# A change to a kernel

A Trainium2 kernel in raw Bass. Each change is traced through the code before it is run; then its result is given, and at the end why.

## The inputs

From the reference program:

~~~python
D_MODEL = 1024
BATCH = 1
SEQ = 512
DEPTH = 2
N_META = 16
D_MIX = D_MODEL
LRU_WIDTH = D_MIX // 2
LRU_HEADS = 8
LRU_HEAD_DIM = LRU_WIDTH // LRU_HEADS
CONV_WIDTH = 4
LRU_C = 8.0
MLA_HEADS = 8
QK_NOPE = 64
QK_ROPE = 32
V_DIM = (D_MIX - LRU_WIDTH) // MLA_HEADS
Q_LORA = 3 * D_MODEL // 8
KV_LORA = D_MODEL // 4
IN_COLS = 2 * LRU_WIDTH + Q_LORA + KV_LORA + QK_ROPE
D_FF = 11 * D_MODEL // 4
ROPE_THETA = 10000.0
Q_BLOCK = 128
EPS = 1e-6
kernel_name = 'hymba_rglru_mla_macaron_sandwich'
~~~

The reference program's inputs, by name, type and shape:

~~~text
x: float32 [1, 512, 1024]
meta_tokens: float32 [16, 1024]
ffn1_pre_g: float32 [2, 1024]
ffn1_w_gate: float32 [2, 1024, 2816]
ffn1_w_up: float32 [2, 1024, 2816]
ffn1_w_down: float32 [2, 2816, 1024]
ffn1_post_g: float32 [2, 1024]
mix_pre_g: float32 [2, 1024]
w_in: float32 [2, 1024, 1696]
lru_conv_w: float32 [2, 4, 512]
lru_conv_b: float32 [2, 512]
lru_w_a: float32 [2, 8, 64, 64]
lru_b_a: float32 [2, 512]
lru_w_x: float32 [2, 8, 64, 64]
lru_b_x: float32 [2, 512]
lru_lambda: float32 [2, 512]
mla_q_norm_g: float32 [2, 384]
mla_w_uq: float32 [2, 384, 768]
mla_kv_norm_g: float32 [2, 256]
mla_w_ukv: float32 [2, 256, 1024]
lru_out_g: float32 [2, 512]
mla_out_g: float32 [2, 512]
w_out: float32 [2, 1024, 1024]
mix_post_g: float32 [2, 1024]
ffn2_pre_g: float32 [2, 1024]
ffn2_w_gate: float32 [2, 1024, 2816]
ffn2_w_up: float32 [2, 1024, 2816]
ffn2_w_down: float32 [2, 2816, 1024]
ffn2_post_g: float32 [2, 1024]
~~~

## The kernel

This version passes the check below. Parts that the changes do not touch are left out, as marked.

~~~python
from contextlib import ExitStack
import numpy as np
import concourse.bass as bass
from concourse import mybir
F32 = mybir.dt.float32
F32R = mybir.dt.float32r
BF16 = mybir.dt.bfloat16
ALU = mybir.AluOpType
ACT = mybir.ActivationFunctionType
AX = mybir.AxisListType
P = 128
EPS = 1e-6
LRU_C = 8.0
N_META = 16
SEQ = 512
T = N_META + SEQ
HALF = T // 2
D = 1024
DC = D // P
CONV = 4
W = 512
WC = W // P
HEADS = 8
NOPE = 64
ROPE = 32
VD = 64
QL = 384
QC = QL // P
KVL = 256
KVC = KVL // P
ROPE_THETA = 10000.0
RING = 4
MASKED = -1e30
PARAMS = [
    ("ffn1_pre_g", DC), ("ffn1_post_g", DC), ("mix_pre_g", DC), ("mix_post_g", DC),
    ("ffn2_pre_g", DC), ("ffn2_post_g", DC), ("lru_conv_w", CONV * WC), ("lru_conv_b", WC),
    ("lru_b_a", WC), ("lru_b_x", WC), ("lru_lambda", WC), ("mla_q_norm_g", QC),
    ("mla_kv_norm_g", KVC), ("lru_out_g", WC), ("mla_out_g", WC),
]
PCOL = {}
NPAR = 0
for _name, _n in PARAMS:
    PCOL[_name] = NPAR
    NPAR += _n
C_ID, C_ONE, C_SEL, C_MASK, C_EPS, C_LNS, NCONST = 0, P, 2 * P, 3 * P, 4 * P, 4 * P + 1, 4 * P + 2
S_XR, S_CQ, S_GATE, S_CKV, S_KR, S_GR, S_V, S_K, S_Q, S_OUT = 0, 4, 7, 8, 10, 11, 15, 16, 17, 21
MIX_TILES = [DC] * 7 + [2 * WC] + [DC] * 7 + [KVC * 4] + [4 * KVC] + [2 * QC] * 4 + [DC] * DC
EXP_TANH_TABLES, LN_EXP_TABLES, SILU_TABLES = 0, 6, 18
WARM_UP = 72
LO_PARTS = 4
ACT_ORDER = {
    0: {(0, 0): [("hi", 0)], (0, 3): [("hi", 1)], (0, 8): [("hi", 2)], (1, 1): [("hi", 3)],
        (1, 4): [("pre", 0)]},
    2: {(0, 1): [("out", 6)], (0, 2): [("hi", 0)], (0, 4): [("hi", 1)], (0, 8): [("hi", 2), ("out", 7)],
        (1, 1): [("hi", 3)], (1, 3): [("pre", 0)]},
    3: {(-1, 6): [("hi", 0)], (0, 0): [("out", 5)], (0, 3): [("out", 6)], (0, 4): [("hi", 1)],
        (0, 7): [("out", 7)], (0, 8): [("hi", 2)], (1, 1): [("hi", 3)], (1, 3): [("pre", 0)]},
}
POOL_ORDER = {0: {(0, 1): (0,), (0, 3): (1,), (0, 6): (2,), (1, 3): (3,)},
              2: {(0, 3): (0,), (0, 5): (1,), (0, 6): (2,), (1, 3): (3,)},
              3: {(0, 1): (0,), (0, 4): (1,), (0, 7): (2,), (1, 3): (3,)}}
def build_program(nc, a, out, depth, d_ff):
    FC = d_ff // P
    FH = FC // 2
    MAXT = max(FH, DC)
    NB = 3 * depth
    assert FC % 2 == 0 and FC >= 6
    tiles = []
    slot0 = []
    for b in range(NB):
        slot0.append(len(tiles))
        tiles += MIX_TILES if b % 3 == 1 else [DC] * (2 * FC) + [FH] * (2 * DC)
    NSLOT = len(tiles)
    MIX_UNITS = dict(xr=WC, cq=QC, gate=2 * WC, ckv=KVC, statq=1, kr=1, statkv=1, gr=WC, sel=1,
                     v=3, k=4, qa=HEADS // 2, statl=1, qb=HEADS // 2, tr=WC, out=DC)
    U = {}
    n = 0
    for b in range(NB):
        U[b, "post"] = U[b, "pre"] = n
        n += 1
        parts = MIX_UNITS if b % 3 == 1 else dict(gu=2 * FC, out=DC)
        for name, k in parts.items():
            U[b, name] = n
            n += k
    U[NB, "post"] = n
    def trimmed(b):
        return b >= NB - 2
    def unit_q(b, hd):
        return U[b, "qa"] + hd if hd < HEADS // 2 else U[b, "qb"] + hd - HEADS // 2
    def pair_of(u):
        return u % 4
    def free_for(u):
        return u // 4 + 1
    def read_out(u):
        return u // 4 + 2
    def slot_used(n):
        return n + 1 + RING
    split = [3 if b % 3 == 1 else 2 for b in range(NB)]
    def events(b, m, s, lead):
        last = DC - 1 - lead
        per = [last + 1 - lead + (k - lead) for k in split]
        first = DC - split[b]
        if m < first:
            return sum(per[:b]) + m + 1 - lead
        return sum(per[:b]) + first - lead + s * (split[b] - lead) + m - first + 1
    def sq_n(b, m, s=1):
        return events(b, m, s, 0)
    def sum_n(b, m, s=1):
        return events(b, m, s, 1)
    def out_slot(b, m):
        return slot0[b] + (S_OUT + m if b % 3 == 1 else 2 * FC + 2 * m + 1)
    def half_n(b, m):
        return sum(split[:b]) + m - (DC - split[b]) + 1
    def seam_n(b, s, k):
        return 2 * DC * b + DC * s + k + 1
    def hsum_n(b, s, k):
        return 2 * (DC - 1) * b + (DC - 1) * s + k
    with ExitStack() as ctx:
        def sem(name):
            return ctx.enter_context(nc.semaphore(name))
        base = [(nc.sbuf_base + 31) // 32 * 32]
        def sb_at(name, offset, shape, dt):
            return nc.alloc_sbuf_tensor_at(name, shape, dt, offset=offset)
        def sb(name, shape, dt):
            size = 2 if dt == BF16 else 4
            for s in shape[1:]:
                size *= s
            t = sb_at(name, base[0], shape, dt)
            base[0] += (size + 31) // 32 * 32
            return t
        CH = T * 4
        h = sb("h", [P, DC, T], F32)
        xh_at = base[0]
        xh = sb("xh", [P, DC, T], F32R)
        xl_at = base[0]
        xl = sb("xl", [P, DC, T], F32R)
        f_ffn = sb_at("f_ffn", xl_at, [P, DC, T], F32)
        raw = sb("raw", [P, RING, MAXT * P], F32)
        whi = sb("whi", [P, RING, MAXT * P], F32R)
        wlo = sb("wlo", [P, RING, MAXT * P], F32R)
        par = sb("par", [P, depth, NPAR], F32)
        half_g = sb("half_g", [P, depth, 2, DC], F32)
        half_b = sb("half_b", [P, depth, 2, WC], F32)
        decay = sb("decay", [P, 2, depth, WC], F32)
        consts = sb("consts", [P, NCONST], F32)
        identb = sb("identb", [P, P], BF16)
        maskb = sb("maskb", [P, P], BF16)
        rs_in = sb("rs_in", [P, T], F32)
        tmp = [sb(f"tmp{i}", [P, T], F32) for i in range(5)]
        small = sb("small", [P, 64], F32)
        arena = base[0]
        hidh = sb_at("hidh", arena, [P, FC, T], F32R)
        hidl = sb_at("hidl", arena + FC * CH, [P, FC, T], F32R)
        off = [arena]
        def over(name, shape, dt, at=None):
            t = sb_at(name, off[0] if at is None else at, shape, dt)
            if at is None:
                size = 4
                for s in shape[1:]:
                    size *= s
                off[0] += (size + 31) // 32 * 32
            return t
        xr_at = off[0]
        xr = over("xr", [P, WC, T + CONV - 1], F32)
        rg = over("rg", [P, WC, T], F32, xr_at)
        ylh = over("ylh", [P, WC, T], F32R, xr_at)
        gr_at = off[0]
        gr = over("gr", [P, WC, T], F32)
        xc = over("xc", [P, WC, T], F32)
        xch_at = off[0]
        xch = over("xch", [P, WC, T], F32R)
        xcl = over("xcl", [P, WC, T], F32R)
        vt = over("vt", [P, 5, HEADS * VD], F32, xch_at)
        ig_at = off[0]
        ig = over("ig", [P, WC, T], F32)
        av_at = off[0]
        av = over("av", [P, WC, T], F32)
        yll = over("yll", [P, WC, T], F32R, av_at)
        cq_at = off[0]
# ... lines 180 to 199 left out
        def kt(hd):
            return kt_of[hd % 2][:, hd // 2, :]
        def qt(hd):
            return qt_of[hd % 2][:, hd // 2, :]
        def f(b, k):
            return f_mix[k // WC][:, k % WC, :] if b % 3 == 1 else f_ffn[:, k, :]
        ps = ctx.enter_context(nc.psum_tensor("ps", [P, 8 * 512], F32))
        def pair(i):
            return ps[:, i * 1024:(i + 1) * 1024]
# ... lines 209 to 213 left out
        def col(name, l, k, p=P):
            c = PCOL[name] + k
            return par[0:p, l, c:c + 1]
        def toks(t2, trim):
            return t2[:, N_META:T] if trim else t2[:, 0:T]
        def span(trim, s):
            return (N_META + s * (SEQ // 2), SEQ // 2) if trim else (s * HALF, HALF)
        def half(t2, trim, s):
            t0, nt = span(trim, s)
            return t2[:, t0:t0 + nt]
        SQUARES = (4, 2)
        def square_of(k, s, trim):
            i = (k - 1) % SQUARES[s]
            if k == 0:
                return half(tmp[4], trim, s)
            if i < 2:
                return half(tmp[i], trim, s)
            return rs_in[:, (i - 2) * HALF:(i - 2) * HALF + span(trim, s)[1]]
        def bank(u, trim, s):
            c0 = pair_of(u) * 1024 + s * 512
            return ps[:, c0:c0 + span(trim, s)[1]]
        def halves(t2, trim):
            return toks(t2, trim).rearrange("p (a b) -> p a b", a=2)
        def unit(u, trim):
            return pair(pair_of(u)).rearrange("p (a b) -> p a b", a=2)[:, :, 0:span(trim, 0)[1]]
        def groups(trim):
            return [span(trim, s) + (512 * s,) for s in range(2)]
# ... lines 241 to 243 left out
        H_PARTS = ((0, 0, 4), (0, 4, 4), (1, 0, 8))
        h_in = [sem(f"h_in{i}") for i in range(len(H_PARTS))]
        rope0_in = sem("rope0_in")
        rope1_in = sem("rope1_in")
        raw_full = [sem(f"raw_full{i}") for i in range(RING)]
        hi_ready = sem("hi_ready")
        lo_ready = sem("lo_ready")
        slots_used = sem("slots_used")
        psum_free = [sem(f"psum_free{i}") for i in range(4)]
        act_chain = sem("act_chain")
# ... lines 254 to 285 left out
        ckvh_ready = sem("ckvh_ready")
        ckvl_ready = sem("ckvl_ready")
        gate_mm = sem("gate_mm")
        decay_ready = sem("decay_ready")
        lru_c = sem("lru_c")
        lru_root = sem("lru_root")
        gelu_ready = sem("gelu_ready")
        y_ready = sem("y_ready")
        ysq_ready = sem("ysq_ready")
        lsum_ready = sem("lsum_ready")
        rs_lru = sem("rs_lru")
        yn_ready = sem("yn_ready")
        ylh_ready = sem("ylh_ready")
        yll_ready = sem("yll_ready")
        sel_mm = sem("sel_mm")
        krope_ready = sem("krope_ready")
        v_mm = sem("v_mm")
        k_mm = sem("k_mm")
        q_mm = sem("q_mm")
        s0_mm = sem("s0_mm")
        s0_max = sem("s0_max")
        s0_exp = sem("s0_exp")
        t0_mm = sem("t0_mm")
        t0_copied = sem("t0_copied")
        o0_mm = sem("o0_mm")
        s_mm = sem("s_mm")
        max_ready = sem("max_ready")
        prob_ready = sem("prob_ready")
        t_mm = sem("t_mm")
        t_act = sem("t_act")
        t_dve = sem("t_dve")
        pv_mm = sem("pv_mm")
        o_copied = sem("o_copied")
        osq_ready = sem("osq_ready")
        osum_ready = sem("osum_ready")
        rs_att0 = sem("rs_att0")
        rs_att = sem("rs_att")
        on_ready = sem("on_ready")
        tr_mm = sem("tr_mm")
        yah_ready = sem("yah_ready")
        out_done = sem("out_done")
        class Chain:
            def __init__(self, eng, s):
                self.eng, self.s, self.n = eng, s, 0
            def link(self, ins):
                self.n += 1
                ins.then_inc(self.s, 1)
                self.eng.wait_ge(self.s, self.n)
        NQ = 4
        ITEMS = HEADS * NQ
        EARLY = HEADS - 2
        OSQ = 2 * NQ
        def keys_of(i):
            return N_META + i * P
        def copied_by_act(i):
            return i <= 2
        def place(e):
            hd, i = e // NQ, e % NQ
            return 2 * 1024 if i == NQ - 1 else (3 * hd + i) % 4 * 512
        def before(e):
            hd, i = e // NQ, e % NQ
            if i == NQ - 1:
                return e - NQ if hd else None
            n = 3 * hd + i - 4
            return n // 3 * NQ + n % 3 if n >= 0 else None
        def score_cols(e):
            c0, nk = place(e), keys_of(e % NQ + 1)
            if e % NQ < NQ - 1:
                return ps[:, c0:c0 + nk]
            return ps[:, c0:c0 + 1024].rearrange("p (a b) -> p a b", a=2)[:, :, 0:HALF]
        def turned_cols(e):
            return ps[:, place(e):place(e) + (e % NQ + 2) * P]
        def meta_turned(c, n):
            return ps[0:N_META, 3 * 512 + c:3 * 512 + c + n]
        def block_of(j):
            return (0, N_META) if j == 0 else (N_META + (j - 1) * P, P)
        def n_meta_layers(l):
            return l
        block = ctx.enter_context(nc.Block())
        @block.sync
        def _(sp):
            def load(n, src, adv=0):
                sp.wait_ge(slots_used, n + 1 + adv)
                k = tiles[n] * P
                sp.dma_start(raw[:, n % RING, 0:k], src).then_inc(raw_full[n % RING], 16)
            for b in range(NB):
                l, s0 = b // 3, slot0[b]
                if b % 3 == 1:
                    for n in range(S_OUT):
                        if n < S_GATE:
                            src = a["w_in"][l, n]
                        elif n == S_GATE:
                            src = a["w_gates"][l]
                        elif n < S_V:
                            src = a["w_in"][l, n - 1]
                        elif n == S_V:
                            src = a["w_v"][l]
                        elif n == S_K:
                            src = a["w_k"][l]
                        else:
                            src = a["w_q"][l, n - S_Q]
                        load(s0 + n, src)
                        if n == RING:
                            sp.dma_start(ropet[1][:, :], a["rope"][1]).then_inc(rope1_in, 16)
                        if n == S_V:
                            sp.wait_ge(cql_ready, QC * (l + 1))
                            sp.dma_start(ropet[0][:, :], a["rope"][0]).then_inc(rope0_in, 16)
                    with sp.Fori(0, DC // 4) as j:
                        for m in range(4):
                            load(s0 + S_OUT + m, a["w_out"][l, j * 4 + m], j * 4)
                else:
                    name = "ffn1" if b % 3 == 0 else "ffn2"
                    with sp.Fori(0, FC // 2) as j:
                        for m in range(2):
                            load(s0 + 2 * m, a[name + "_gate"][l, j * 2 + m], j * 4)
                            load(s0 + 2 * m + 1, a[name + "_up"][l, j * 2 + m], j * 4)
                    with sp.Fori(0, DC // 2) as j:
                        for m in range(2):
                            for q in range(2):
                                load(s0 + 2 * FC + 2 * m + q, a[name + "_down"][l, j * 2 + m, q], j * 4)
            for s in range(2):
                for k in range(DC):
                    sp.wait_ge(h_ready, seam_n(NB - 1, s, k))
                    sp.dma_start(out[k][:, s * (SEQ // 2):(s + 1) * (SEQ // 2)], half(h[:, k, :], True, s))\
                        .then_inc(out_done, 16)
            sp.wait_ge(out_done, 16 * 2 * DC)
        @block.gpsimd
        def _(pool):
            def lo(n, adv=0):
                pool.wait_ge(hi_ready, n + 1 + adv)
                r, k = n % RING, tiles[n] * P
                for p in range(LO_PARTS):
                    at = slice(p * k // LO_PARTS, (p + 1) * k // LO_PARTS)
                    ins = nc.gpsimd.tensor_tensor(wlo[:, r, at], raw[:, r, at], whi[:, r, at].bitcast(F32),
                                                  ALU.subtract)
                ins.then_inc(lo_ready, 1)
            def lo_run(first, last):
                n = first
                while n < last:
                    k = n
                    while k < last and tiles[k] == tiles[n]:
                        k += 1
                    rounds = (k - n) // RING
                    if rounds > 1:
                        with pool.Fori(0, rounds) as j:
                            for m in range(RING):
                                lo(n + m, j * RING)
                        n += rounds * RING
                    while n < k:
                        lo(n)
                        n += 1
            def seam(b):
                trim = b > 0 and trimmed(b - 1)
                order = POOL_ORDER[split[b - 1] if b else 0]
                for s in range(2):
                    hs = half(tmp[4], trim, s)
                    for k in range(1, DC):
                        for q in order.get((s, k), ()):
                            lo(slot0[b] + q)
                        pool.wait_ge(hsq_ready, seam_n(b, s, k))
                        if k > 1:
                            pool.wait_ge(hsum_ready, hsum_n(b, s, k - 1))
                        nc.gpsimd.tensor_tensor(hs, hs, square_of(k, s, trim), ALU.add)\
                            .then_inc(hsum_ready, 1)
            for b in range(NB):
                seam(b)
                lo_run(slot0[b] + RING, slot0[b + 1] if b + 1 < NB else NSLOT)
        @block.scalar
        def _(act):
            chain = Chain(act, act_chain)
            act.dma_start(par[:, :, :], a["params"]).then_inc(par_in, 16)
            for i, (s, k0, nk) in enumerate(H_PARTS):
                act.dma_start(h[:, k0:k0 + nk, s * HALF:(s + 1) * HALF],
                              a["x"][k0:k0 + nk, :, s * HALF:(s + 1) * HALF].rearrange("k p t -> p k t"))\
                    .then_inc(h_in[i], 16)
                if i == 0:
                    act.dma_start(consts[:, :], a["consts"]).then_inc(consts_in, 16)
            def tables(i):
                act.add_instruction(mybir.InstLoadActFuncSet(name=nc.get_next_instruction_name(),
                                                             act_func_set_id=i, ins=[], outs=[]))
            def hi(n, adv=0):
                if n < NSLOT:
                    r, k = n % RING, tiles[n] * P
                    act.wait_ge(raw_full[r], 16 * (n // RING + 1) + adv * 4)
                    nc.scalar.activation(whi[:, r, 0:k], raw[:, r, 0:k], ACT.Copy).then_inc(hi_ready, 1)
            def inv_rms(dst, u, n, trim=False, bias=0.0):
                nc.scalar.activation(halves(dst, trim), unit(u, trim), ACT.Ln, scale=1.0 / n,
                                     bias=eps).then_inc(psum_free[pair_of(u)], 1)
                act.wait_ge(psum_free[pair_of(u)], read_out(u))
                return nc.scalar.activation(toks(dst, trim), toks(dst, trim), ACT.Exp, scale=-0.5, bias=bias)
            def rms_ln_half(dst, u, n, trim, s):
                return nc.scalar.activation(half(dst, trim, s), bank(u, trim, s), ACT.Ln, scale=1.0 / n,
                                            bias=eps)
            def operand_half(b, k, s):
                l, trim = b // 3, b > 0 and trimmed(b - 1)
                g = ("ffn1_pre_g", "mix_pre_g", "ffn2_pre_g")[b % 3]
                if b == 0:
                    for i, (hs, k0, _) in enumerate(H_PARTS):
                        if (s, k) == (hs, k0):
                            act.wait_ge(h_in[i], 16)
                else:
                    act.wait_ge(h_ready, seam_n(b - 1, s, k))
                nc.scalar.activation(half(xh[:, k, :], trim, s), half(h[:, k, :], trim, s), ACT.Copy,
                                     scale=col(g, l, k)).then_inc(xh_ready, 1)
                ring = SQUARES[s]
                if k > ring:
                    act.wait_ge(hsum_ready, hsum_n(b, s, k - ring))
                nc.scalar.activation(square_of(k, s, trim), half(h[:, k, :], trim, s),
                                     ACT.Square).then_inc(hsq_ready, 1)
            def rs_pre_half(b, s):
                u, trim = U[b, "pre"], b > 0 and trimmed(b - 1)
                act.wait_ge(stat_pre, 2 * b + s + 1)
                ln = rms_ln_half(rs_in, u, D, trim, s)
                if s == 0:
                    chain.link(ln)
                else:
                    ln.then_inc(psum_free[pair_of(u)], 1)
                    act.wait_ge(psum_free[pair_of(u)], read_out(u))
                nc.scalar.activation(half(rs_in, trim, s), half(rs_in, trim, s), ACT.Exp, scale=-0.5)\
                    .then_inc(rs_pre, 1)
            def post_gain(b, m):
                return col("mix_post_g", b // 3, m) if b % 3 == 1 else half_g[:, b // 3, b % 3 // 2, m:m + 1]
            def output_chunk(b, m):
                trim, u = trimmed(b), U[b, "out"] + m
                act.wait_ge(slots_used, slot_used(out_slot(b, m)))
                if m >= 3:
                    act.wait_ge(sum_ready, sum_n(b, m - 2))
                sq = tmp[4] if m == 0 else tmp[m % 2]
                nc.scalar.activation(halves(sq, trim), unit(u, trim), ACT.Square).then_inc(sq_ready, 1)
                nc.scalar.activation(halves(f(b, m), trim), unit(u, trim), ACT.Copy,
                                     scale=post_gain(b, m)).then_inc(psum_free[pair_of(u)], 1)
            def output_half(b, m, s):
                l, trim, u = b // 3, trimmed(b), U[b, "out"] + m
                if s == 0:
                    act.wait_ge(half_mm, half_n(b, m))
                else:
                    act.wait_ge(slots_used, slot_used(out_slot(b, m)))
                act.wait_ge(sum_ready, sum_n(b, m - 2, s))
                nc.scalar.activation(half(tmp[m % 2], trim, s), bank(u, trim, s), ACT.Square)\
                    .then_inc(sq_ready, 1)
                ins = nc.scalar.activation(half(f(b, m), trim, s), bank(u, trim, s), ACT.Copy,
                                           scale=post_gain(b, m))
                if s == 1:
                    ins.then_inc(psum_free[pair_of(u)], 1)
            def rs_post_half(b, s):
                u, trim = U[b, "post"], trimmed(b - 1)
                act.wait_ge(stat_post, 2 * (b - 1) + s + 1)
                chain.link(rms_ln_half(tmp[2], u, D, trim, s))
                nc.scalar.activation(bank(u, trim, s), half(tmp[2], trim, s), ACT.Exp, scale=-0.5)\
                    .then_inc(rs_post, 1)
            def seam(b):
                first = DC - split[b - 1] if b else DC
                order = ACT_ORDER[0 if b == 0 else split[b - 1]]
                def at(s, k):
                    for what, i in order.get((s, k), ()):
                        if what == "out":
                            output_half(b - 1, i, 1)
                        elif b < NB and what == "hi":
                            hi(slot0[b] + i)
                        elif b < NB:
                            rs_pre_half(b, 0)
                for m in range(first, DC):
                    output_half(b - 1, m, 0)
                    at(-1, m)
                for s in range(2):
                    if b > 0:
# ... lines 552 to 564 left out
            def ffn(b):
                s0, f0 = slot0[b], (b // 3 * 2 + b % 3 // 2) * FC
                u0, trim = U[b, "gu"], b > 0 and trimmed(b - 1)
                def hidden(m, it=0):
                    adv = it * RING
                    ug = u0 + 2 * m
                    mm = m + 2 * it
                    act.wait_ge(psum_free[pair_of(ug)], read_out(ug) + it)
                    nc.scalar.activation(toks(tmp[2], trim), toks(tmp[0], trim), ACT.Silu).then_inc(silu_ready, 1)
                    hi(s0 + 2 * m + RING, adv)
                    act.wait_ge(hid_ready, f0 + mm + 1)
                    nc.scalar.activation(toks(hidh[:, mm, :], trim), toks(tmp[3], trim),
                                         ACT.Copy).then_inc(hidh_ready, 1)
                    hi(s0 + 2 * m + 1 + RING, adv)
                hidden(0)
                hidden(1)
# ... lines 581 to 586 left out
                for m in range(DC - split[b]):
                    hi(out_slot(b, m) - 1 + RING)
                    output_chunk(b, m)
                    hi(out_slot(b, m) + RING)
            def mixer(b):
                l, s0 = b // 3, slot0[b]
# ... lines 593 to 600 left out
                for g, dst in enumerate((rg, ig)):
                    for c in range(WC):
# ... lines 603 to 605 left out
                        else:
                            act.wait_ge(slots_used, slot_used(s0 + S_GATE))
                        nc.scalar.activation(halves(dst[:, c, :], False), unit(u, False), ACT.Tanh,
                                             scale=0.5, bias=half_b[:, l, g, c:c + 1])\
# ... lines 610 to 652 left out
                for i in range(3):
# ... lines 654 to 656 left out
                    else:
                        act.wait_ge(slots_used, slot_used(s0 + S_V))
                    n = 2 if i < 2 else 1
                    nc.scalar.activation(vt[:, 2 * i:2 * i + n, :],
# ... lines 661 to 663 left out
                for i in range(HEADS // 2):
# ... lines 665 to 667 left out
                    else:
                        act.wait_ge(slots_used, slot_used(s0 + S_K))
                    nc.scalar.activation(halves(kt(2 * i)[0:NOPE], False), unit(u, False)[0:NOPE],
                                         ACT.Copy)
# ... lines 672 to 741 left out
                for m in range(DC - split[b]):
                    output_chunk(b, m)
                    if m < RING:
                        hi(out_slot(b, m) + RING)
            def transposed_copy_act(l, e):
                E, i = ITEMS * l + e, e % NQ + 1
                act.wait_ge(t_mm, E + 1)
                if e >= 3:
                    act.wait_ge(pv_mm, E - 2)
                nc.scalar.activation(probT[e % 3][:, 0:(i + 1) * P], turned_cols(e), ACT.Copy).then_inc(t_act, 1)
# ... lines 752 to 759 left out
        def _(dve):
# ... lines 761 to 764 left out
            def sm(i):
                return small[:, i * depth * WC:(i + 1) * depth * WC].rearrange("p (l c) -> p l c", l=depth)
# ... lines 767 to 797 left out
                def scratch(k, s):
                    return tmp[3][:, k % 2 * HALF:k % 2 * HALF + span(trim, s)[1]]
                def step(k, s):
                    if k >= 2 or s == 1:
                        dve.wait_ge(h_ready, seam_n(b - 1, s, k - 2))
                    nc.vector.tensor_tensor(scratch(k, s), half(f(b - 1, k), trim, s),
                                            bank(U[b, "post"], trim, s), ALU.mult).then_inc(step_ready, 1)
                def residual(k, s):
                    dve.wait_ge(step_ready, seam_n(b - 1, s, k))
                    hk = half(h[:, k, :], trim, s)
                    nc.vector.tensor_tensor(hk, hk, scratch(k, s), ALU.add).then_inc(h_ready, 1)
                def operand_lo(k, s):
                    dve.wait_ge(xh_ready, seam_n(b, s, k))
                    nc.vector.scalar_tensor_tensor(half(xl[:, k, :], trim, s), half(h[:, k, :], trim, s),
                                                   col(g, l, k), half(xh[:, k, :], trim, s).bitcast(F32),
                                                   ALU.mult, ALU.subtract).then_inc(xl_ready, 1)
# ... lines 814 to 828 left out
            def add_square(b, m, s=None):
                trim = trimmed(b)
                part = toks if s is None else lambda t2, trim: half(t2, trim, s)
                n = 1 if s is None else s
                dve.wait_ge(sq_ready, sq_n(b, m, n))
                if m >= 2:
                    dve.wait_ge(sum_ready, sum_n(b, m - 1, n))
                acc = part(tmp[4], trim)
                nc.vector.tensor_tensor(acc, acc, part(tmp[m % 2], trim), ALU.add).then_inc(sum_ready, 1)
            def output_sum(b):
                for m in range(1, DC - split[b]):
                    add_square(b, m)
                for m in range(DC - split[b], DC - 1):
                    add_square(b, m, 0)
            def ffn(b):
                s0, f0 = slot0[b], (b // 3 * 2 + b % 3 // 2) * FC
                u0, trim = U[b, "gu"], b > 0 and trimmed(b - 1)
                def hidden(m, it=0):
                    adv, mm = it * RING, m + 2 * it
                    ug, uu = u0 + 2 * m, u0 + 2 * m + 1
                    dve.wait_ge(slots_used, slot_used(s0 + 2 * m) + adv)
                    nc.vector.tensor_tensor(halves(tmp[0], trim), unit(ug, trim), halves(rs_in, trim),
                                            ALU.mult).then_inc(psum_free[pair_of(ug)], 1)
                    dve.wait_ge(slots_used, slot_used(s0 + 2 * m + 1) + adv)
                    nc.vector.tensor_tensor(halves(tmp[1], trim), unit(uu, trim), halves(rs_in, trim),
                                            ALU.mult).then_inc(psum_free[pair_of(uu)], 1)
# ... lines 855 to 871 left out
            def scaled(dst, u, n):
                dve.wait_ge(slots_used, slot_used(n))
                nc.vector.tensor_tensor(halves(dst, False), unit(u, False), halves(rs_in, False),
                                        ALU.mult).then_inc(psum_free[pair_of(u)], 1)
                dve.wait_ge(psum_free[pair_of(u)], read_out(u))
            def mixer(b):
                l, s0 = b // 3, slot0[b]
                dve.wait_ge(rs_pre, 2 * (b + 1))
                dve.wait_ge(slots_used, slot_used(s0))
                nc.vector.memset(xr[:, :, 0:CONV - 1], 0.0)
                for c in range(WC):
# ... lines 883 to 915 left out
                u = U[b, "kr"]
                dve.wait_ge(slots_used, slot_used(s0 + S_KR))
                nc.vector.tensor_tensor(halves(tmp[4][0:kr2], False), unit(u, False)[0:kr2],
                                        halves(tmp[4][0:kr2], False), ALU.mult)\
# ... lines 920 to 958 left out
                def queries(hd):
                    u = unit_q(b, hd)
                    if hd % 2 == 0:
                        dve.wait_ge(q_mm, HEADS // 2 * l + hd // 2 + 1)
                    else:
                        dve.wait_ge(slots_used, slot_used(s0 + S_Q + hd // 2))
                    nc.vector.tensor_tensor(halves(qt(hd), False), unit(u, False),
                                            halves(ropet[hd % 2], False), ALU.mult)\
                        .then_inc(psum_free[pair_of(u)], 1)
# ... lines 968 to 975 left out
                def lru_lo(c):
                    dve.wait_ge(ylh_ready, WC * l + c + 1)
                    nc.vector.scalar_tensor_tensor(yll[:, c, :], xc[:, c, :], col("lru_out_g", l, c),
                                                   ylh[:, c, :].bitcast(F32), ALU.mult,
                                                   ALU.subtract).then_inc(yll_ready, 1)
# ... lines 981 to 987 left out
                def meta_maxima():
                    s0p = meta_turned(0, P).rearrange("p (h k) -> p h k", h=HEADS)
                    dve.wait_ge(s0_mm, m0 + 1)
                    nc.vector.tensor_reduce(mx, s0p, AX.X, ALU.max).then_inc(s0_max, 1)
                    dve.wait_ge(s0_max, 2 * m0 + 1)
                    nc.vector.tensor_tensor(p0, s0p, mx.unsqueeze(2).broadcast_to([nm, HEADS, nm]),
                                            ALU.subtract).then_inc(s0_max, 1)
                def meta_copy():
                    dve.wait_ge(s0_exp, m0 + 1)
                    chain.link(nc.vector.tensor_reduce(dn, p0, AX.X, ALU.add))
                    dve.wait_ge(t0_mm, m0 + 1)
                    nc.vector.tensor_copy(probT[2][0:nm, 0:P], meta_turned(0, P)).then_inc(t0_copied, 1)
                    chain.link(nc.vector.reciprocal(dn, dn))
                def meta_outputs():
                    dve.wait_ge(o0_mm, m0 + 1)
                    nc.vector.tensor_tensor(
                        osb0[0:nm, :].rearrange("p (h d) -> p h d", h=HEADS),
                        ps[0:nm, 7 * 512:8 * 512].rearrange("p (h d) -> p h d", h=HEADS),
                        dn.unsqueeze(2).broadcast_to([nm, HEADS, VD]), ALU.mult).then_inc(t0_copied, 1)
                def head_out(hd):
                    H = HEADS * l + hd
                    rd = small[:, 56:60]
                    dve.wait_ge(pv_mm, ITEMS * l + NQ * (hd + 1))
                    chain.link(nc.vector.reciprocal(rd, small[:, 16 + NQ * (hd % 2):20 + NQ * (hd % 2)]))
                    nc.vector.tensor_tensor(
                        osb[:, :, hd * VD:(hd + 1) * VD],
                        pair(3)[:, (hd % 2) * 512:(hd % 2) * 512 + NQ * VD].rearrange("p (i d) -> p i d", i=NQ),
                        rd.unsqueeze(2).broadcast_to([P, NQ, VD]), ALU.mult).then_inc(o_copied, 1)
                if not trimmed(b):
                    meta_maxima()
                for e in range(ITEMS + 3):
                    if e == 4 and not trimmed(b):
                        meta_outputs()
                    q = e - 2
                    if 0 <= q < ITEMS and not copied_by_act(q % NQ + 1):
                        Q, i = ITEMS * l + q, q % NQ + 1
                        dve.wait_ge(t_mm, Q + 1)
                        if q >= 3:
                            dve.wait_ge(pv_mm, Q - 2)
                        nc.vector.tensor_copy(probT[q % 3][:, 0:(i + 1) * P], turned_cols(q))\
                            .then_inc(t_dve, 1)
                    if e < ITEMS:
                        E, i = ITEMS * l + e, e % NQ + 1
                        dve.wait_ge(s_mm, E + 1)
                        if e >= 4:
                            dve.wait_ge(prob_ready, E - 3)
                        nc.vector.tensor_reduce(small[:, 8 + e % 4:9 + e % 4], score_cols(e),
                                                AX.X if i < NQ else AX.XY, ALU.max,
                                                negate=True).then_inc(max_ready, 1)
                    if e == 2 and not trimmed(b):
                        meta_copy()
                    if e == 5:
                        lru_lo(WC - 1)
                    if e >= 3 and (e - 3) % NQ == NQ - 1:
                        head_out((e - 3) // NQ)
                if not trimmed(b):
                    dve.wait_ge(rs_att0, n_meta_layers(l) + 1)
                    nc.vector.tensor_scalar(osb0[0:N_META, :], osb0[0:N_META, :], small[0:N_META, 36:37],
                                            None, ALU.mult).then_inc(on_ready, 1)
                dve.wait_ge(osq_ready, OSQ * (l + 1) + n_meta_layers(l) + (0 if trimmed(b) else 1))
                nc.vector.tensor_tensor(small[:, 24:28], small[:, 24:28], small[:, 60:64], ALU.add)\
                    .then_inc(osum_ready, 1)
                dve.wait_ge(rs_att, l + 1)
                for c in range(WC):
                    o = osb[:, :, c * P:(c + 1) * P]
                    nc.vector.tensor_tensor(o, o, small[:, 32:36].unsqueeze(2).broadcast_to([P, NQ, P]),
                                            ALU.mult).then_inc(on_ready, 1)
                for c in range(WC):
                    dve.wait_ge(yah_ready, WC * l + c + 1)
                    u = U[b, "tr"] + c
                    pr, g = pair(pair_of(u)), col("mla_out_g", l, c)
                    if not trimmed(b):
                        nc.vector.scalar_tensor_tensor(xl[:, WC + c, 0:N_META], pr[:, 512:512 + N_META], g,
                                                       xh[:, WC + c, 0:N_META].bitcast(F32), ALU.mult,
                                                       ALU.subtract)
                    nc.vector.scalar_tensor_tensor(xl[:, WC + c, N_META:T], pr[:, 0:SEQ], g,
                                                   xh[:, WC + c, N_META:T].bitcast(F32), ALU.mult,
                                                   ALU.subtract).then_inc(psum_free[pair_of(u)], 1)
                output_sum(b)
            def square_sum(b, name, z, nch, n0, acc, done):
                for c in range(nch):
                    scaled(z[:, c, :], U[b, name] + c, n0 + c)
                    if c == 0:
                        chain.link(nc.vector.tensor_tensor(acc[:, :], z[:, c, :], z[:, c, :], ALU.mult))
                    else:
                        chain.link(nc.vector.tensor_tensor(tmp[4][:, :], z[:, c, :], z[:, c, :], ALU.mult))
                        ins = nc.vector.tensor_tensor(acc[:, :], acc[:, :], tmp[4][:, :], ALU.add)
                        if c == nch - 1:
                            ins.then_inc(done, 1)
                        else:
                            chain.link(ins)
            for b in range(NB):
                seam(b)
                if b % 3 == 1:
                    mixer(b)
                else:
                    ffn(b)
            seam(NB)
        @block.tensor
        def _(pe):
            pe.sem_inc(slots_used, RING)
            for i in range(4):
                pe.sem_inc(psum_free[i], 1)
            pe.wait_ge(zeros_ready, 1)
            with pe.Fori(0, WARM_UP // 8):
                for _ in range(8):
                    nc.tensor.matmul(pair(3)[:, 0:P], maskb[:, :], maskb[:, :], start=True, stop=True)
            def mm(o, w, x, start, stop):
                return nc.tensor.matmul(o, w, x, start=start, stop=stop)
            def tile(u, n, t, xhk, xlk, grp, first, last):
                pr, r = pair(pair_of(u)), n % RING
                wh, wl = whi[:, r, t * P:(t + 1) * P], wlo[:, r, t * P:(t + 1) * P]
                for w, x, start, stop in ((wh, xhk, first, False), (wh, xlk, False, False),
                                          (wl, xhk, False, last)):
                    for t0, nt, c0 in grp:
                        ins = mm(pr[:, c0:c0 + nt], w, x[:, t0:t0 + nt], start, stop)
                return ins
            def slot_in(n, adv=0):
                pe.wait_ge(lo_ready, n + 1 + adv)
            def unit_free(u, it=0):
                pe.wait_ge(psum_free[pair_of(u)], free_for(u) + it)
            def product(u, n, trim, adv=0, it=0, led=False, leads=False):
                slot_in(n, adv)
                if not led:
                    unit_free(u, it)
                for k in range(DC):
                    if leads and k == DC - 1:
                        unit_free(u + 1, it)
                    ins = tile(u, n, k, xh[:, k, :], xl[:, k, :], groups(trim), k == 0, k == DC - 1)
                ins.then_inc(slots_used, 1)
            def opening(b, u, n, trim):
                first, second = groups(trim)
                for q in range(3):
                    slot_in(n + q)
                    unit_free(u + q)
                    for k in range(DC):
                        if q == 0:
                            pe.wait_ge(xl_ready, seam_n(b, 0, k))
                        tile(u + q, n + q, k, xh[:, k, :], xl[:, k, :], [first], k == 0, k == DC - 1)
                    if q == 0 and b > 0:
                        stat_out(b - 1, 1)
                stat_in(b, 0)
                for k in range(DC - 2):
                    pe.wait_ge(xl_ready, seam_n(b, 1, k))
                    for q in range(3):
                        tile(u + q, n + q, k, xh[:, k, :], xl[:, k, :], [second], k == 0, False)
                for q in range(3):
                    if q == 2:
                        stat_in(b, 1)
                    for k in range(DC - 2, DC):
                        if q == 0:
                            pe.wait_ge(xl_ready, seam_n(b, 1, k))
                        ins = tile(u + q, n + q, k, xh[:, k, :], xl[:, k, :], [second], False, k == DC - 1)
                    ins.then_inc(slots_used, 1)
            def output(b, x):
                trim, Q = trimmed(b), 1 if b % 3 == 1 else 2
                per = len(x) // Q
                def chunk(m, grp, taking, giving):
                    u = U[b, "out"] + m
                    if taking and (m == 0 and b % 3 == 1 or not giving):
                        unit_free(u)
                    for k in range(len(x)):
                        n, t = out_slot(b, m) + 1 - Q + k // per, k % per
                        if taking and t == 0:
                            slot_in(n)
                        if taking and m == 0 and b % 3 != 1 and t == 0:
                            pe.wait_ge(hidl_ready, (b // 3 * 2 + b % 3 // 2) * FC + k + per)
                        if m < DC - split[b] - 1 and k == len(x) - 1:
                            unit_free(u + 1)
                        if m == 0 and b % 3 == 1 and k >= WC:
                            tr = U[b, "tr"] + k - WC
                            pe.wait_ge(psum_free[pair_of(tr)], read_out(tr))
                        ins = tile(u, n, t, x[k][0], x[k][1], grp, k == 0, k == len(x) - 1)
                        if giving and t == per - 1:
                            ins.then_inc(slots_used, 1)
                        elif not giving and k == len(x) - 1:
                            ins.then_inc(half_mm, 1)
                        if m == DC - split[b] and not taking and k == (FH - 1 if b % 3 != 1 else 2):
                            stat_out(b, 0)
                for m in range(DC - split[b]):
                    chunk(m, groups(trim), True, True)
                for s in range(2):
                    for m in range(DC - split[b], DC):
                        chunk(m, groups(trim)[s:s + 1], s == 0, s == 1)
            def partition_sum(u, trim, srcs, s):
                unit_free(u)
                for i, src in enumerate(srcs):
                    for t0, nt, c0 in groups(trim):
                        ins = mm(pair(pair_of(u))[:, c0:c0 + nt], ones, src[:, t0:t0 + nt],
                                 i == 0, i == len(srcs) - 1)
                ins.then_inc(s, 1)
            def half_sum(u, trim, s, srcs, done):
                for i, src in enumerate(srcs):
                    ins = mm(bank(u, trim, s), ones, half(src, trim, s), i == 0, i == len(srcs) - 1)
                ins.then_inc(done, 1)
            def stat_in(b, s):
                if b == s == 0:
                    pe.wait_ge(consts_in, 16)
                pe.wait_ge(hsum_ready, hsum_n(b, s, DC - 1))
                if b == s == 0:
                    unit_free(U[b, "pre"])
                half_sum(U[b, "pre"], b > 0 and trimmed(b - 1), s, [tmp[4]], stat_pre)
            def stat_out(b, s):
                pe.wait_ge(sum_ready, sum_n(b, DC - 2, s))
                pe.wait_ge(sq_ready, sq_n(b, DC - 1, s))
                if s == 0:
                    unit_free(U[b + 1, "post"])
                half_sum(U[b + 1, "post"], trimmed(b), s, [tmp[4], tmp[(DC - 1) % 2]], stat_post)
            def ffn(b):
                s0 = slot0[b]
                u0, tin = U[b, "gu"], b > 0 and trimmed(b - 1)
                opening(b, u0, s0, tin)
                product(u0 + 3, s0 + 3, tin, leads=True)
                with pe.Fori(0, FC // 2 - 1) as j:
                    for m in range(4):
                        product(u0 + 4 + m, s0 + 4 + m, tin, adv=j * RING, it=j, led=True, leads=True)
                output(b, [(hidh[:, k, :], hidl[:, k, :]) for k in range(FC)])
            def mixer(b):
# ... lines 1206 to 1216 left out
                for g in range(2 * WC):
# ... lines 1218 to 1221 left out
                    ins = tile(u, n, g, xch[:, c, :], xcl[:, c, :], grp, True, True)
                    ins.then_inc(gate_mm if g < 2 * WC - 1 else slots_used, 1)
                for c in range(KVC):
                    product(U[b, "ckv"] + c, s0 + S_CKV + c, False)
# ... lines 1226 to 1242 left out
                pe.wait_ge(ckvl_ready, KVC * (l + 1))
                r = n % RING
                for i in range(3):
                    u = U[b, "v"] + i
                    unit_free(u)
                    for q in range(2 if i < 2 else 1):
                        t0 = block_of(2 * i + q)[0]
                        o = pair(pair_of(u))[:, q * 512:(q + 1) * 512]
                        for c in range(KVC):
# ... lines 1252 to 1254 left out
                            ins = mm(o, ckvl[:, c, t0:t0 + P], whi[:, r, wv], False, c == KVC - 1)
                    ins.then_inc(v_mm if i < 2 else slots_used, 1)
                n = s0 + S_K
                slot_in(n)
                for i in range(HEADS // 2):
                    u = U[b, "k"] + i
                    unit_free(u)
                    for c in range(KVC):
                        ins = tile(u, n, KVC * i + c, ckvh[:, c, :], ckvl[:, c, :], grp, c == 0, c == KVC - 1)
                    ins.then_inc(k_mm if i < HEADS // 2 - 1 else slots_used, 1)
                pe.wait_ge(cql_ready, QC * (l + 1))
                for hd in range(HEADS):
# ... lines 1267 to 1270 left out
                    for c in range(QC):
                        ins = tile(u, n, QC * (hd % 2) + c, cqh[:, c, :], cql[:, c, :], grp,
                                   c == 0, c == QC - 1)
                    ins.then_inc(slots_used if hd % 2 else q_mm, 1)
                    if hd == HEADS // 2 - 1:
                        pe.wait_ge(lsum_ready, 3 * (l + 1))
# ... lines 1277 to 1303 left out
                def meta_scores():
                    for hd in range(HEADS):
                        o = meta_turned(hd * nm, nm)
                        mm(o, qt(hd)[:, 0:nm], kt(hd)[:, 0:nm], True, False)
                        ins = mm(o, identb[0:nm, 0:nm], maskb[0:nm, 0:nm], False, True)
                    ins.then_inc(s0_mm, 1)
                def meta_transposes():
                    pe.wait_ge(s0_exp, m0 + 1)
                    for hd in range(HEADS):
                        ins = mm(meta_turned(hd * nm, nm), prob[3][0:nm, hd * nm:(hd + 1) * nm],
                                 ident[0:nm, 0:nm], True, True)
                    ins.then_inc(t0_mm, 1)
                def meta_outputs():
                    pe.wait_ge(t0_copied, 2 * m0 + 1)
                    for hd in range(HEADS):
                        ins = mm(ps[0:nm, 7 * 512 + hd * VD:7 * 512 + (hd + 1) * VD],
                                 probT[2][0:nm, hd * nm:(hd + 1) * nm],
                                 vt[0:nm, 0, hd * VD:(hd + 1) * VD], True, True)
                    ins.then_inc(o0_mm, 1)
# ... lines 1323 to 1336 left out
                def copied(e):
                    full, i = ITEMS // 2 * l + e // NQ * 2, e % NQ + 1
                    if copied_by_act(i):
                        pe.wait_ge(t_act, full + i)
                    else:
                        pe.wait_ge(t_dve, full + i - 2)
                def transposes(e):
                    E, i = ITEMS * l + e, e % NQ + 1
                    pe.wait_ge(prob_ready, E + 1)
                    for j in range(i + 1):
                        k0, c0 = block_of(j)[0], place(e) + j * P
                        ins = nc.tensor.transpose(ps[:, c0:c0 + P], prob[e % 4][:, k0:k0 + P], ident)
                    ins.then_inc(t_mm, 1)
# ... lines 1350 to 1382 left out
def _feature_columns(v):
    v = v.reshape(v.shape[0], -1, P)
    return v.transpose(0, 2, 1)
def _tiles(w, rows, cols):
    return w.reshape(w.shape[0], rows, P, cols, P).transpose(0, 3, 2, 1, 4).reshape(w.shape[0], cols, P, rows * P)
def _block_diagonal(w):
    L, H, n, _ = w.shape
    o = np.zeros((L, P, H // 2, P), w.dtype)
    for h in range(H):
        s = (h % 2) * n
        o[:, s:s + n, h // 2, s:s + n] = w[:, h]
    return o
def _swap(w):
    n = ROPE // 2
    return np.concatenate([w[..., n:], w[..., :n]], axis=-1)
def _consts():
    c = np.zeros((P, NCONST), np.float32)
    c[:, C_ID:C_ID + P] = np.eye(P)
    c[:, C_ONE:C_ONE + P] = 1.0
    for i in range(ROPE):
        for q in range(P // ROPE):
            c[i, C_SEL + q * ROPE + i] = 1.0
            c[ROPE + i, C_SEL + q * ROPE + i] = 1.0
    c[:, C_MASK:C_MASK + P] = np.triu(np.full((P, P), MASKED), 1)
    c[:, C_EPS] = EPS
    c[:, C_LNS] = -0.5 * np.log(NOPE + ROPE)
    return c
def _rope():
    inv = (1.0 / (np.float32(ROPE_THETA) ** (np.arange(0, ROPE, 2, dtype=np.float32) / np.float32(ROPE))))
    ang = np.arange(T, dtype=np.float32)[None, :] * inv.astype(np.float32)[:, None]
    cos, sin = np.cos(ang), np.sin(ang)
    factors = np.concatenate([cos, cos, -sin, sin], axis=0)
    one = np.ones((NOPE, T))
    return np.stack([np.concatenate([one, factors]), np.concatenate([factors, one])]).astype(np.float32)
def kernel(**inputs):
# ... lines 1418 to 1421 left out
    FC = d_ff // P
# ... lines 1423 to 1453 left out
    a = {n[3:]: nc.dram_tensor(n, v.shape, mybir.dt.from_np(v.dtype), kind="ExternalInput").ap()
         for n, v in arrays.items()}
    out = nc.dram_tensor("out_t", (DC, P, SEQ), F32, kind="ExternalOutput").ap()
# ... lines 1457 to 1461 left out
~~~

## The check

Each version is built for the chip and then run in the instruction-level simulator with its race detector on. The run must end, and the outputs must be finite and agree with the reference within bounds. A version can fail by a data race, a semaphore race, a deadlock, NaN or inf, wrong values, a read of memory that it has not written, or a refusal by the build. The simulator fills memory that was never written with NaN and refuses most reads of bytes that still belong to an earlier tile.

## Change 1, to the kernel above

~~~diff
--- before.py
+++ after.py
@@ -94,6 +94,8 @@
     def read_out(u):
         return u // 4 + 2
     def slot_used(n):
+        return n + 1 + RING
+    def lo_made(n):
         return n + 1 + RING
     split = [3 if b % 3 == 1 else 2 for b in range(NB)]
     def events(b, m, s, lead):
@@ -365,7 +367,7 @@
         @block.sync
         def _(sp):
             def load(n, src, adv=0):
-                sp.wait_ge(slots_used, n + 1 + adv)
+                sp.wait_ge(lo_ready, n + 1 + adv)
                 k = tiles[n] * P
                 sp.dma_start(raw[:, n % RING, 0:k], src).then_inc(raw_full[n % RING], 16)
             for b in range(NB):
@@ -386,6 +388,7 @@
                             src = a["w_q"][l, n - S_Q]
                         load(s0 + n, src)
                         if n == RING:
+                            sp.wait_ge(slots_used, slot_used(s0 - 1))
                             sp.dma_start(ropet[1][:, :], a["rope"][1]).then_inc(rope1_in, 16)
                         if n == S_V:
                             sp.wait_ge(cql_ready, QC * (l + 1))
@@ -466,6 +469,8 @@
             def hi(n, adv=0):
                 if n < NSLOT:
                     r, k = n % RING, tiles[n] * P
+                    if n >= RING:
+                        act.wait_ge(slots_used, slot_used(n - RING) + adv)
                     act.wait_ge(raw_full[r], 16 * (n // RING + 1) + adv * 4)
                     nc.scalar.activation(whi[:, r, 0:k], raw[:, r, 0:k], ACT.Copy).then_inc(hi_ready, 1)
             def inv_rms(dst, u, n, trim=False, bias=0.0):
@@ -1086,6 +1091,7 @@
         @block.tensor
         def _(pe):
             pe.sem_inc(slots_used, RING)
+            pe.sem_inc(lo_ready, RING)
             for i in range(4):
                 pe.sem_inc(psum_free[i], 1)
             pe.wait_ge(zeros_ready, 1)
@@ -1103,7 +1109,7 @@
                         ins = mm(pr[:, c0:c0 + nt], w, x[:, t0:t0 + nt], start, stop)
                 return ins
             def slot_in(n, adv=0):
-                pe.wait_ge(lo_ready, n + 1 + adv)
+                pe.wait_ge(lo_ready, lo_made(n) + adv)
             def unit_free(u, it=0):
                 pe.wait_ge(psum_free[pair_of(u)], free_for(u) + it)
             def product(u, n, trim, adv=0, it=0, led=False, leads=False):
~~~

### Trace

1. The diff, hunk by hunk.
- `lo_made(n)` is added and returns n+1+RING, the same number as `slot_used(n)`.
- `load` on SP waits on `lo_ready` instead of `slots_used`, at n+1+adv. It guards the DMA into `raw[:, n%4]`.
- In the mixer, before the `ropet[1]` DMA, SP waits `slots_used >= slot_used(s0-1)`.
- `hi` on ACT waits `slots_used >= slot_used(n-RING)+adv` for n >= 4, before it writes `whi[:, r]`.
- PE gives `lo_ready` an opening +4.
- `slot_in` waits `lo_made(n)+adv`.
No shape, buffer or bank changes.

2. Counts. After lo(0) to lo(n), `lo_ready` holds 4+n+1 = n+5. `slot_in(n)` waits n+5, so tile n's low part exists. In the ffn loop, `product(u0+4+m, s0+4+m, adv=j*4)` at j=3, m=2 means tile s0+18. The wait is s0+6+5+12 = s0+23 = 18+s0+5, which is exact.

3. Is `raw` free when a load overwrites it? load(0) to load(3) wait for 1 to 4, which PE's +4 meets. load(4) waits for 5, so lo(0) is done. `raw` is read by the ACT copy in `hi` and by the four subtractions in `lo`. `lo(n)` begins with `pool.wait_ge(hi_ready, n+1+adv)`, so the ACT read precedes it. The increment sits on the last of four pieces; each Q7 core takes instructions in order and completion needs all eight, as the Trainium skill's GPSIMD page says. All readers are therefore finished. In `w_out`, j=1, m=3: the wait is s0+24+1+4 = s0+29, reached by lo(s0+24). That tile held the slot before s0+28, so it closes.

4. Can two DMAs mix on one `raw_full[r]`? load(n+4) needs lo(n), which needs hi(n), which has seen `16*(n//RING+1)` in full. Only one DMA per slot semaphore is in flight, which meets the Trainium skill's warning about shared DMA semaphores.

5. `lo_ready` now has two incrementers, PE and Pool. Could a different increment meet a low wait? Pool's first increment follows hi(0), raw_full[0] at 16, load(0) and `lo_ready >= 1`, and so follows PE's +4. Values 1 to 4 come only from PE and every later one from Pool in tile order. No ambiguity exists.

6. Who protects `whi` and `wlo`, once SP no longer waits for PE? hi(4) waits `slot_used(0)` = 5, reached when PE ends tile 0 (4+1). For a middle trip, `hidden(2, it=2)` calls hi(s0+8, 8): it waits s0+4+1+4+8 = s0+17, the completion of tile s0+12, the former occupant before s0+16. lo(n) writes `wlo` after hi(n), and so also after PE's reads. In `opening`, each of tiles 0 to 2 increments only after its second-half products. In `chunk`, split tiles increment only when `giving`. No early release occurs.

7. Does the new ACT wait close a cycle? Formerly load(n) waited for `slots_used >= n+1`, and hi(n) waited for that load. The new wait in hi(n) has the same value, so ACT is held no longer than before. At the seam, hi(slot0[b]) waits for tile slot0[b]-4. In the ffn split of 2, the last four tiles are the split ones, and this one is the tile before s0-3, namely s0-4, the first split tile. Its release needs second-half work whose first-half evacuation and hi calls precede this position under the old order too. The required event is identical, so no cycle is added.

8. The `ropet[1]` DMA. The old load(s0+4) implied PE past tile s0; the new explicit wait is s0-1+1+4 = s0+4, the end of the preceding ffn's last down tile. That tile's increment comes at the last k of the last second-half chunk, after the final reads of `hidh`/`hidl`. Pending DVE seam work reads `f_ffn`, which lies over `xl`, outside the arena. The address of `ropet` is in left-out lines; nothing printed places it elsewhere. The needed tiles up to s0-1 are already loaded, so SP cannot hang here.

9. `ropet[0]`: load(s0+15) used to imply tile s0+11 finished; now it implies only its low part. The DMA still follows `cql_ready >= QC*(l+1)`, which is after the old ffn and the last conversion of `cq`. The placement is left out, so whether anything else lived there cannot be established.

10. The last trips. The output DMAs wait on `h_ready`, not on loads. `hi` keeps its `n < NSLOT` test, and every tile is still loaded, split and consumed once. The opening increments come before `zeros_ready` on PE, so SP's first load is released.

11. Weighing: the riskiest printed access is the early overwrite of `raw`, closed by `lo_ready` chaining through `hi_ready`; the overwrite of `whi` is closed by the new wait in `hi`. The rope placements leave a small doubt. The forecast is that the version passes.

Verdict before the run: it passes the check (chance of passing: 87 in 100).

### Result

The version passed the check.

## Why change 1 passed

A near version failed with a data race:

~~~text
RaceCondition: Single-core race (core 0)
WRITE(ropet1_99) without proper synchronization with prior op READ(hidl_71) which is PE instruction #3243, but this WRITE is only synchronized with PE instructions through #3178. The current op is SDMA packets on HWDGE queue of SP (qSPDynamicHW) engines 0,1,2,3,4,5,6,7,8,9,10,11,12,13,14,15 (#65 on engine 0).
Prior Instruction I-6998 :  PE Matmult out=[dt.float32@ps_set+512:[[4096, 128], [1, 264]]] in=[dt.float32r@hidl_71_set+11352:[[11616, 128], [1, 264]], dt.float32r@whi_54_set+5504:[[5632, 128], [1, 128]]] start_tensor_calc=False stop_tensor_calc=False tile_size=(128, 128) tile_position=(0, 0) 
[cut]
~~~

From that version to this one:

~~~diff
--- before.py
+++ after.py
@@ -389,4 +389,5 @@
                         load(s0 + n, src)
                         if n == RING:
+                            sp.wait_ge(slots_used, slot_used(s0 - 1))
                             sp.dma_start(ropet[1][:, :], a["rope"][1]).then_inc(rope1_in, 16)
                         if n == S_V:
~~~

The riskiest point is the `ropet[1]` DMA. Its protection used to come from `load(s0+4)` waiting on `slots_used`, and this change moves that wait to `lo_ready`. For b = 1, slot0 is 2*22+16 = 60. In the near version, load(64) waits for `lo_ready` 65, so lo(60), which follows hi(60). That `hi` only waits for `slots_used` 61, which is tile 56. ACT's earlier `("out", 6)` adds `slot_used(out_slot(0, 6))`, which is tile 57. Tiles 58 and 59 may still be reading `hidl`.

The message names such a read. Offset 11352 is 21*528+264, so k = 21, second half. `whi` offset 5504 is 3*1408+1280, so ring slot 3, t = 10: tile 59, the last down tile. From PE #3178 to #3243 is 65, which fits the end of tile 57 if only matmuls are numbered in between (two tiles of 33, less one). The message also shows that `ropet1` overlaps `hidl`.

The added `sp.wait_ge(slots_used, slot_used(s0 - 1))` waits for 64. PE reaches that only through `ins.then_inc(slots_used, 1)` on tile 59's final matmul, after every `hidl` read. The deciding rule comes from the code and the message: a DMA that reuses these bytes must wait for their last reader. In the near version `lo_ready` 65 proves that tile 60's `raw` and its split are finished, and of PE's tiles only those through 57.

The trace in hindsight. The forecast was right. Step 8 decided it: it noticed the ordering lost from `load(s0+4)` and recounted the explicit wait as s0+4, at the last down tile. Steps 3, 5 and 6 close the other risks: `raw` through lo and hi, the opening increments, and `whi`/`wlo` through the new wait in `hi`. 

Step 8 left the address of `ropet` open because its lines are left out. The near message settles that `ropet1` overlaps `hidl`. Step 9 also rested on left-out lines for `ropet[0]`; the pass settles that doubt for the simulator only. Running this kernel on a chip: not run.

To carry over. When a load's wait moves from the consumer's semaphore to an earlier producer's, check each later DMA on that queue that relied on the old wait for memory other than the loaded buffer, and count which consumer tile its remaining waits really prove.
